# A change to a kernel

A Trainium2 kernel in Tile. Each change is traced through the code before it is run; then its result is given, and at the end why.

## The reference

~~~python
import numpy as np
def setup_inputs():
    N, E, D = 512, 65536, 1024
    return {
        "features": np.random.randn(N, D).astype(np.float32),
        "src": np.random.randint(0, N, size=(E,)).astype(np.int64),
        "dst": np.random.randint(0, N, size=(E,)).astype(np.int64),
        "w": np.random.randn(D, D).astype(np.float32),
    }
def reference(features, src, dst, w):
    N, D = features.shape
    src_feat = features[src]
    msg = src_feat @ w
    out = np.zeros((N, D), dtype=np.float32)
    np.add.at(out, dst, msg)
    return out.astype(np.float32)
import numpy as _np_drawn
_drawn = setup_inputs
def setup_inputs():
    _np_drawn.random.seed(125018694)
    return _drawn()
~~~

## The kernel

This version passes the check below.

~~~python
from contextlib import ExitStack
import concourse.bass as bass
import concourse.tile as tile
from concourse import bass_utils, mybir
from concourse._compat import with_exitstack
from concourse.masks import make_identity
F32 = mybir.dt.float32
F16 = mybir.dt.float16
BF16 = mybir.dt.bfloat16
F8 = mybir.dt.float8e5
F8E4 = mybir.dt.float8e4
I32 = mybir.dt.int32
I16 = mybir.dt.int16
Alu = mybir.AluOpType
Act = mybir.ActivationFunctionType
DR = mybir.MatmulPerfMode.DoubleRow
P = 128
N = 512
D = 1024
E = 65536
NT = E // P
NS = N // P
ND = D // P
LANES = 4
KR = 32
KU = 29
BK = 4
BT = LANES * BK
NB = NT // BT
NG = NT // LANES
WD, WS = 64, 32
NW = WS + WD
FAR = -(2.0 ** 32)
UNIT = 2.0 ** 14
CHUNKS = (32, 64, 96, 160, 160)
def count_in_full(ctx, tc, sb, ring, psum, raw, f_sb, w_sb, ident, out):
    nc = tc.nc
    ft_sb = sb.tile([P, ND, NS, P], F16, name="ft_sb")
    h_sb = sb.tile([P, NS, D], F16, name="h_sb")
    for i in range(NS):
        ps = psum.tile([P, ND, P], F16, name="ft_ps", tag="bank")
        for m in range(ND):
            nc.tensor.transpose(ps[:, m, :], f_sb[:, i, m * P : (m + 1) * P], ident[:])
        nc.vector.tensor_copy(ft_sb[:, :, i, :], ps[:])
        for h in range(2):
            ps = psum.tile([P, 512], F32, name="h_ps", tag="bank")
            for m in range(ND):
                nc.tensor.matmul(
                    ps[:], ft_sb[:, m, i, :], w_sb[:, m, h * 512 : (h + 1) * 512], start=(m == 0), stop=(m == ND - 1)
                )
            nc.vector.tensor_copy(h_sb[:, i, h * 512 : (h + 1) * 512], ps[:])
    keys = sb.tile([P, 2, NT], I16, name="keys")
    low = sb.tile([P, NT], I16, name="low")
    nc.vector.tensor_copy(keys[:, 1, :], raw[:, 0, :, 0])
    nc.vector.tensor_copy(low[:], raw[:, 1, :, 0])
    nc.vector.tensor_scalar(keys[:, 0, :], low[:], 384, None, op0=Alu.bitwise_and)
    nc.vector.tensor_scalar(low[:], low[:], 127, None, op0=Alu.bitwise_and)
    half = sb.tile([P, 2, NT], I16, name="half")
    nc.vector.tensor_scalar(half[:, 0, :], low[:], 1, None, op0=Alu.logical_shift_right)
    nc.vector.tensor_scalar(half[:, 1, :], low[:], 1, 6, op0=Alu.bitwise_and, op1=Alu.logical_shift_left)
    for a in range(2):
        nc.vector.tensor_tensor(keys[:, 0, :], keys[:, 0, :], half[:, a, :], op=Alu.add)
    W = 4
    wide = sb.tile([P, N], I16, name="wide")
    nc.gpsimd.iota(wide[:], pattern=[[1, N]], base=0, channel_multiplier=0)
    zero = sb.tile([P, N], BF16, name="zero")
    nc.vector.memset(zero[:], 0.0)
    full = [psum.tile([P, N], F32, name=f"full{i}", tag="bank") for i in range(NS)]
    for i in range(NS):
        nc.tensor.matmul(full[i][:], zero[:, 0:P], zero[:], start=True, stop=False, skip_group_check=True)
    key = sb.tile([P, 2, W], I16, name="key")
    hot = sb.tile([P, 2, W, N], BF16, name="hot")
    with tc.For_i(0, NT, W) as t:
        nc.vector.tensor_copy(key[:, 0, :], keys[:, 0, bass.ds(t, W)])
        nc.vector.tensor_copy(key[:, 1, :], keys[:, 1, bass.ds(t, W)])
        for a in range(2):
            nc.vector.tensor_tensor(
                hot[:, a],
                wide[:].unsqueeze(1).broadcast_to([P, W, N]),
                key[:, a].unsqueeze(2).broadcast_to([P, W, N]),
                op=Alu.is_equal,
            )
        for u in range(W):
            for i in range(NS):
                nc.tensor.matmul(
                    full[i][:], hot[:, 0, u, i * P : (i + 1) * P], hot[:, 1, u, :],
                    start=False, stop=False, skip_group_check=True,
                )
    whole = sb.tile([P, N], I32, name="whole")
    part = sb.tile([P, N], I32, name="part")
    c16 = sb.tile([P, 2, NS, N], F16, name="c16")
    for i in range(NS):
        nc.tensor.matmul(full[i][:], zero[:, 0:P], zero[:], start=False, stop=True, skip_group_check=True)
        nc.vector.tensor_copy(whole[:], full[i][:])
        nc.vector.tensor_scalar(part[:], whole[:], 255, None, op0=Alu.bitwise_and)
        nc.vector.tensor_copy(c16[:, 0, i, :], part[:])
        nc.vector.tensor_scalar(part[:], whole[:], 8, None, op0=Alu.logical_shift_right)
        nc.vector.tensor_copy(c16[:, 1, i, :], part[:])
    for b in range(NS):
        o_sb = ring.tile([P, D], F32, name="o_full", tag="o_sb")
        for h in range(2):
            ps = [psum.tile([P, 512], F32, name=f"part_ps{a}", tag="bank") for a in range(2)]
            for a in range(2):
                for i in range(NS):
                    nc.tensor.matmul(
                        ps[a][:], c16[:, a, i, b * P : (b + 1) * P], h_sb[:, i, h * 512 : (h + 1) * 512],
                        start=(i == 0), stop=(i == NS - 1),
                    )
            o = o_sb[:, h * 512 : (h + 1) * 512]
            nc.vector.tensor_copy(o, ps[0][:])
            nc.vector.scalar_tensor_tensor(o, ps[1][:], 256.0, o, op0=Alu.mult, op1=Alu.add)
        nc.sync.dma_start(out[b * P : (b + 1) * P, :], o_sb[:])
@with_exitstack
def kernel_body(
    ctx: ExitStack,
    tc: tile.TileContext,
    features: bass.AP,
    src: bass.AP,
    dst: bass.AP,
    w: bass.AP,
    out: bass.AP,
):
    nc = tc.nc
    sb = ctx.enter_context(tc.tile_pool(name="sb", bufs=1))
    ring = ctx.enter_context(tc.tile_pool(name="ring", bufs=4))
    acc = ctx.enter_context(tc.tile_pool(name="acc", bufs=1, space=bass.MemoryType.PSUM))
    psum = ctx.enter_context(tc.tile_pool(name="psum", bufs=7, space=bass.MemoryType.PSUM))
    def bank(name, dtype=F32, cols=512):
        return psum.tile([P, cols], dtype, name=name, tag="bank")
    order = ExitStack()
    order.enter_context(tc.manual_schedule())
    v = nc.vector
    raw = sb.tile([P, 2, NT, 4], I16, name="raw")
    src_v = src.rearrange("(p j) -> p j", p=P)
    dst_v = dst.rearrange("(p j) -> p j", p=P)
    for lo, hi in ((0, 32), (32, 128), (128, NT)):
        nc.sync.dma_start(raw[:, 0, lo:hi], dst_v[:, lo:hi].bitcast(I16))
        nc.sync.dma_start(raw[:, 1, lo:hi], src_v[:, lo:hi].bitcast(I16))
    f_sb = sb.tile([P, NS, D], F16, name="f_sb")
    w_sb = sb.tile([P, ND, D], F16, name="w_sb")
    def load_f(a):
        nc.gpsimd.dma_start(
            f_sb[64 * a : 64 * a + 64], features.rearrange("(i q a) d -> a q i d", i=NS, a=2)[a]
        )
    def load_w(h):
        nc.gpsimd.dma_start(
            w_sb[:, 4 * h : 4 * h + 4, :],
            w[512 * h : 512 * h + 512, :].rearrange("(m p) d -> p m d", p=P),
        )
    lane_row = sb.tile([P, 1], I16, name="lane_row")
    nc.gpsimd.iota(lane_row[:], pattern=[[0, 1]], base=0, channel_multiplier=1)
    ident = sb.tile([P, P], F16, name="ident")
    make_identity(nc, ident[:])
    ones = sb.tile([P, 1], F32, name="ones")
    nc.gpsimd.memset(ones[:], 1.0)
    feats = [sb.tile([P, max(CHUNKS) // BK, KR, BK], BF16, name=f"feat{a}") for a in range(2)]
    for a in range(2):
        nc.gpsimd.memset(feats[a][:, :, KU:KR, :], 0.0)
    blank = sb.tile([P, 512], BF16, name="blank")
    v.memset(blank[:], 0.0)
    junk = bank("junk")
    def warm(n):
        for _ in range(n):
            nc.tensor.matmul(junk[:], blank[:, 0:P], blank[:], start=True, stop=True)
    wkey = sb.tile([P, 3, 3], I16, name="wkey")
    codes = sb.tile([P, 3, KR], BF16, name="codes")
    code_t = sb.tile([P, 3, KR], BF16, name="code_t")
    v.memset(codes[:], 0.0)
    for j in range(2):
        v.tensor_scalar(
            wkey[:, :, j], lane_row[:].broadcast_to([P, 3]), 2 * j, 3,
            op0=Alu.logical_shift_right, op1=Alu.bitwise_and,
        )
    v.tensor_scalar(wkey[:, 0, 2:3], lane_row[:], 4, 1, op0=Alu.logical_shift_right, op1=Alu.bitwise_and)
    v.tensor_scalar(wkey[:, 1, 2:3], wkey[:, 0, 2:3], 2.0, None, op0=Alu.add)
    v.tensor_copy(wkey[:, 2, 2:3], wkey[:, 0, 2:3])
    def code(o, keys, k):
        v.tensor_scalar(o, keys, float(k), FAR, op0=Alu.not_equal, op1=Alu.mult)
    for k in range(4):
        code(codes[:, 0:2, k : k + 17 : 8], wkey[:, 0:2, :], k)
        code(codes[:, 2, 4 + k : 13 + k : 8], wkey[:, 2, 0:2], k)
        code(codes[:, 2, 20 + k : 21 + k], wkey[:, 2, 2:3], k % 2)
        v.memset(codes[:, 0:2, 24 + k : 25 + k], 60.0 * 256.0 ** k)
    v.memset(codes[:, 2, 28:29], 1.0)
    v.transpose(code_t[:].rearrange("p g w -> p (g w)"), codes[:].rearrange("p g r -> p (g r)"))
    warm(9)
    x16 = sb.tile([P, 2, NT], I16, name="x16")
    odd = sb.tile([P, NT], I16, name="odd")
    field = sb.tile([P, NT], I16, name="field")
    byte = sb.tile([P, NT], BF16, name="byte")
    todo = []
    ready = [0]
    credit = [0.0]
    def do():
        op, ns, z = todo.pop(0)
        op()
        credit[0] -= ns
        ready[0] = z or ready[0]
    def spend(ns):
        credit[0] += ns
        while todo and credit[0] >= todo[0][1]:
            do()
    def need(z):
        while ready[0] < z:
            do()
            credit[0] = max(credit[0], 0.0)
    def then(op, n, rate, z=None):
        todo.append((op, 70 + n * rate, z))
    def bits(o, x, sh, m, n):
        then(lambda: v.tensor_scalar(o, x, sh, m, op0=Alu.logical_shift_right, op1=Alu.bitwise_and), n, 0.26)
    def mac(o, a, s, b, n):
        then(lambda: v.scalar_tensor_tensor(o, a, s, b, op0=Alu.mult, op1=Alu.add), n, 1.04)
    dig = sb.tile([P, 4, 2, NT], I16, name="dig")
    rows = sb.tile([P, NG, P], BF16, name="rows")
    def prep(a, lo, n):
        c = slice(lo, lo + n)
        z = (lo + n) // BK
        feat = feats[a % 2][:, 0 : n // BK]
        def by4(x):
            return x.rearrange("p (g t) -> p g t", t=BK)
        def hot4(k):
            then(lambda: v.tensor_scalar(
                feat[:, :, k : k + 25 : 4, :].rearrange("p g j t -> p j g t"),
                dig[:].rearrange("p j a c -> p (j a) c")[:, 0:7, c].rearrange("p j (g t) -> p j g t", t=BK),
                float(k), None, op0=Alu.is_equal), 7 * n, 0.26)
        then(lambda: v.tensor_copy(x16[:, :, c], raw[:, :, c, 0]), 2 * n, 1.04)
        x, xd, xs = x16[:, :, c], x16[:, 0, c], x16[:, 1, c]
        bits(field[:, c], xs, 7, 3, n)
        bits(odd[:, c], xd, 0, 1, n)
        bits(dig[:, 0, :, c], x, 3, 3, 2 * n)
        mac(field[:, c], odd[:, c], 4.0, field[:, c], n)
        bits(dig[:, 1, :, c], x, 5, 3, 2 * n)
        then(lambda: v.tensor_scalar(byte[:, c], field[:, c], 12.0, 4.0, op0=Alu.mult, op1=Alu.add), n, 0.26)
        bits(dig[:, 2, 0, c], xd, 7, 3, n)
        bits(dig[:, 2, 1, c], xs, 0, 1, n)
        bits(dig[:, 3, :, c], x, 1, 3, 2 * n)
        for k in range(4):
            hot4(k)
        mac(feat.bitcast(I16)[:, :, 28, :], by4(dig[:, 3, 1, c]), 1024.0, by4(byte[:].bitcast(I16)[:, c]), n)
        def turn(g0, g1):
            then(lambda: v.transpose(
                rows[:, g0:g1, :].rearrange("p g e -> p (g e)").bitcast(I32),
                feat[:, g0 - lo // BK : g1 - lo // BK].rearrange("p g r t -> p (g r t)").bitcast(I32)
                .rearrange("p (g r t) -> p g t r", r=KR, t=2),
            ), 16 * 4 * (g1 - g0), 1.04, g1)
        for g0 in range(lo // BK, z, 8):
            turn(g0, min(g0 + 8, z))
    hot = [None] * NB
    def score(b):
        ps = [psum.tile([P, BK, NW], F32, name=f"score{l}", tag="bank", padded_shape=[P, BK, 128]) for l in range(LANES)]
        for k in range(BK):
            for l in range(LANES):
                r = slice(KR * l, KR * l + KU)
                nc.tensor.matmul(
                    ps[l][:, k, :], rows[r, b * BK + k, :], code_t[r].rearrange("r g w -> r (g w)"), start=True, stop=True
                )
        return ps
    def clip(b, ps):
        hot[b] = [ring.tile([P, BK, NW], I32, name=f"hot{l}", tag="hot", bufs=16) for l in range(LANES)]
        for l in range(LANES):
            if l in (() if b < 6 else (1, )):
                v.tensor_scalar(hot[b][l][:], ps[l][:], 0.0, None, op0=Alu.max)
            else:
                nc.scalar.activation(hot[b][l][:], ps[l][:], Act.Relu)
        spend((1400 if b < 6 else 800))
    cnt = acc.tile([P, 256], F32, name="cnt", tag="cnt", padded_shape=[P, 512])
    def count(b):
        for l in range(LANES):
            o8 = hot[b][l][:].rearrange("p k w -> p (k w)").bitcast(F8).rearrange("p (k c) -> p k c", k=BK)
            for k in range(0, BK, 2):
                nc.tensor.matmul(
                    cnt[:],
                    o8[:, k : k + 2, 4 * WD : 4 * NW],
                    o8[:, k : k + 2, 0 : 4 * WD],
                    start=(b == 0 and l == 0 and k == 0),
                    stop=(b == NB - 1 and l == LANES - 1 and k == BK - 2),
                    perf_mode=DR,
                )
    for a, n in enumerate(CHUNKS):
        prep(a, sum(CHUNKS[:a]), n)
    def before(b):
        return [c for c in range(NB) if min(c + 2, NB) == b]
    for b in range(NB + 1):
        for c in before(b):
            count(c)
        if b == NB:
            break
        need((b + 1) * BK)
        clip(b, score(b))
        warm((0 if b > 1 else 3 - 2 * b))
        if b == 14:
            go = sb.tile([1, 1], I16, name="go")
            nc.gpsimd.tensor_copy(go[:], x16[0:1, 0, ready[0] * BK - 1 : ready[0] * BK])
            load_f(0)
            load_f(1)
            load_w(0)
            load_w(1)
    v_i = sb.tile([P, 256], I32, name="v_i")
    v.tensor_scalar(v_i[:], cnt[:], UNIT, None, op0=Alu.mult)
    dig_i = sb.tile([P, 2, NS, 256], I32, name="dig_i")
    sums = sb.tile([P, 3], F32, name="sums")
    spare = sb.tile([P, NS * 256], BF16, name="spare")
    def digit(j, i):
        k = 3 * i + 12 * j
        if k == 21:
            v.tensor_scalar(dig_i[:, j, i, :], v_i[:], k, None, op0=Alu.logical_shift_right)
        else:
            v.tensor_scalar(dig_i[:, j, i, :], v_i[:], k, 7, op0=Alu.logical_shift_right, op1=Alu.bitwise_and)
    digit(0, 0)
    digit(0, 1)
    v.tensor_reduce(sums[:, 2:3], cnt[:], axis=mybir.AxisListType.X, op=Alu.max)
    for i in range(2, NS):
        digit(0, i)
    for i in range(NS):
        digit(1, i)
    v.tensor_scalar(sums[:, 2:3], sums[:, 2:3], 2.0**24 / UNIT, 2.0**20, op0=Alu.is_ge, op1=Alu.mult)
    for j in range(2):
        nc.scalar.activation(
            spare[:], dig_i[:, j].rearrange("p i c -> p (i c)"), Act.Copy, accum_out=sums[:, j : j + 1]
        )
    at_ps = [bank(f"at{m}") for m in range(ND - 1)]
    at_ps.append(acc.tile([P, 512], F32, name="at_last", tag="cnt"))
    at_sb = sb.tile([P, ND, 2, 256], F16, name="at_sb")
    for j in range(2):
        c = slice(256 * j, 256 * j + 256)
        for i in range(NS):
            for m in range(ND):
                nc.tensor.matmul(
                    at_ps[m][:, c], f_sb[:, i, m * P : (m + 1) * P], dig_i[:, j, i, :].bitcast(F8E4)[:, 0::4],
                    start=(i == 0), stop=(i == NS - 1),
                )
        for m in range(ND):
            if m % 2:
                v.tensor_scalar(at_sb[:, m, j, :], at_ps[m][:, c], 2.0**9, None, op0=Alu.mult)
            else:
                nc.scalar.activation(at_sb[:, m, j, :], at_ps[m][:, c], Act.Copy, scale=2.0**9)
    out_v = out.rearrange("(b p two) d -> two b p d", p=P, two=2)
    flag = sb.tile([1, 1], I32, name="flag")
    rs = sb.tile([P, 1], F32, name="rs")
    v.tensor_reduce(rs[:], sums[:], axis=mybir.AxisListType.X, op=Alu.add)
    for n, (j, b) in enumerate(((0, 0), (0, 1), (1, 0), (1, 1))):
        o_sb = ring.tile([P, D], F32, name="o_sb", tag="o_sb")
        for lo, hi in ((0, 512), (512, 1024)) if n < 3 else ((0, 512), (512, 768), (768, 1024)):
            ps = bank("o_ps", cols=hi - lo) if hi - lo == 512 else psum.tile(
                [P, hi - lo], F32, name="o_half", tag="bank", padded_shape=[P, 512])
            for m in range(ND):
                nc.tensor.matmul(
                    ps[:], at_sb[:, m, j, b * P : (b + 1) * P], w_sb[:, m, lo:hi], start=(m == 0), stop=(m == ND - 1)
                )
            if hi - lo == 512:
                (nc.scalar.copy if lo == 0 else v.tensor_copy)(o_sb[:, lo:hi], ps[:])
                nc.sync.dma_start(out_v[j, b, :, lo:hi], o_sb[:, lo:hi])
            else:
                mid = (lo + hi) // 2
                nc.scalar.copy(o_sb[:, lo:mid], ps[:, 0 : mid - lo])
                nc.scalar.dma_start(out_v[j, b, :, lo:mid], o_sb[:, lo:mid])
                v.tensor_copy(o_sb[:, mid:hi], ps[:, mid - lo :])
                nc.sync.dma_start(out_v[j, b, :, mid:hi], o_sb[:, mid:hi])
        if n == 0:
            tot_ps = psum.tile([1, 1], F32, name="tot_ps", tag="bank", padded_shape=[P, 512])
            nc.tensor.matmul(tot_ps[:], rs[:], ones[:], start=True, stop=True)
            v.tensor_scalar(flag[:], tot_ps[:], float(E), None, op0=Alu.not_equal)
    order.close()
    over = nc.values_load(flag[0:1, 0:1], min_val=0, max_val=1)
    with tc.If(over > 0):
        count_in_full(ctx, tc, sb, ring, psum, raw, f_sb, w_sb, ident, out)
_INS = ['features', 'src', 'dst', 'w']
_OUTS = [((512, 1024), 'float32')]
def kernel(**inputs):
    import numpy as _np
    import concourse.bacc as _bacc
    import concourse.tile as _tile
    from concourse import mybir as _mybir
    from concourse.bass_utils import run_bass_kernel_spmd as _run
    nc = _bacc.Bacc("TRN2", target_bir_lowering=False, num_devices=1)
    arrays, args = {}, []
    for name in _INS:
        a = _np.ascontiguousarray(inputs[name])
        if a.dtype.kind in "iu":
            a = a.astype(_np.int64)
        arrays[f"in_{name}_dram"] = a
        args.append(nc.dram_tensor(f"in_{name}_dram", a.shape, _mybir.dt.from_np(a.dtype), kind="ExternalInput").ap())
    for i, (shape, dtype) in enumerate(_OUTS):
        dt = _mybir.dt.from_np(_np.dtype(dtype))
        args.append(nc.dram_tensor(f"out_{i}_dram", shape, dt, kind="ExternalOutput").ap())
    with _tile.TileContext(nc) as tc:
        kernel_body(tc, *args)
    r = _run(nc, [arrays], core_ids=[0])
    got = tuple(r.results[0][f"out_{i}_dram"] for i in range(len(_OUTS)))
    return got[0]
~~~

## The check

Each version is built for the chip and then run in the instruction-level simulator with its race detector on. The run must end, and the outputs must be finite and agree with the reference within bounds. A version can fail by a data race, a semaphore race, a deadlock, NaN or inf, wrong values, a read of memory that it has not written, or a refusal by the build. The simulator fills memory that was never written with NaN and refuses most reads of bytes that still belong to an earlier tile. Tile gives a tile its slot at its first write; tiles of one tag take their slots in the order in which the code first writes them, while other ready work may be reordered; a deadlock over slots is found when the kernel is built.

## Change 1, to the kernel above

~~~diff
--- before.py
+++ after.py
@@ -33,8 +33,10 @@
 FAR = -(2.0 ** 32)
 UNIT = 2.0 ** 14
 CHUNKS = (32, 64, 96, 160, 160)
-def count_in_full(ctx, tc, sb, ring, psum, raw, f_sb, w_sb, ident, out):
+def count_in_full(ctx, tc, sb, ring, psum, raw, f_sb, w_sb, out):
     nc = tc.nc
+    ident = sb.tile([P, P], F16, name="ident")
+    make_identity(nc, ident[:])
     ft_sb = sb.tile([P, ND, NS, P], F16, name="ft_sb")
     h_sb = sb.tile([P, NS, D], F16, name="h_sb")
     for i in range(NS):
@@ -97,7 +99,7 @@
         nc.vector.tensor_scalar(part[:], whole[:], 8, None, op0=Alu.logical_shift_right)
         nc.vector.tensor_copy(c16[:, 1, i, :], part[:])
     for b in range(NS):
-        o_sb = ring.tile([P, D], F32, name="o_full", tag="o_sb")
+        o_sb = ring.tile([P, D], F32, name="o_full", tag="o_full", bufs=1)
         for h in range(2):
             ps = [psum.tile([P, 512], F32, name=f"part_ps{a}", tag="bank") for a in range(2)]
             for a in range(2):
@@ -135,7 +137,7 @@
     dst_v = dst.rearrange("(p j) -> p j", p=P)
     for lo, hi in ((0, 32), (32, 128), (128, NT)):
         nc.sync.dma_start(raw[:, 0, lo:hi], dst_v[:, lo:hi].bitcast(I16))
-        nc.sync.dma_start(raw[:, 1, lo:hi], src_v[:, lo:hi].bitcast(I16))
+        (nc.scalar if lo == 0 else nc.sync).dma_start(raw[:, 1, lo:hi], src_v[:, lo:hi].bitcast(I16))
     f_sb = sb.tile([P, NS, D], F16, name="f_sb")
     w_sb = sb.tile([P, ND, D], F16, name="w_sb")
     def load_f(a):
@@ -147,43 +149,38 @@
             w_sb[:, 4 * h : 4 * h + 4, :],
             w[512 * h : 512 * h + 512, :].rearrange("(m p) d -> p m d", p=P),
         )
-    lane_row = sb.tile([P, 1], I16, name="lane_row")
-    nc.gpsimd.iota(lane_row[:], pattern=[[0, 1]], base=0, channel_multiplier=1)
-    ident = sb.tile([P, P], F16, name="ident")
-    make_identity(nc, ident[:])
+    word = sb.tile([P, 3], I16, name="word")
+    for l in range(LANES):
+        nc.gpsimd.iota(word[KR * l : KR * l + KR, :], pattern=[[KR, 3]], base=0, channel_multiplier=1)
+    codes = sb.tile([P, 3, KR], BF16, name="codes")
+    nc.gpsimd.memset(codes[:], 0.0)
+    for k in range(4):
+        nc.gpsimd.memset(codes[:, 0:2, 24 + k : 25 + k], 60.0 * 256.0 ** k)
+    nc.gpsimd.memset(codes[:, 2, 28:29], 1.0)
     ones = sb.tile([P, 1], F32, name="ones")
     nc.gpsimd.memset(ones[:], 1.0)
     feats = [sb.tile([P, max(CHUNKS) // BK, KR, BK], BF16, name=f"feat{a}") for a in range(2)]
     for a in range(2):
         nc.gpsimd.memset(feats[a][:, :, KU:KR, :], 0.0)
-    blank = sb.tile([P, 512], BF16, name="blank")
+    blank = sb.tile([P, P], BF16, name="blank")
     v.memset(blank[:], 0.0)
     junk = bank("junk")
     def warm(n):
         for _ in range(n):
-            nc.tensor.matmul(junk[:], blank[:, 0:P], blank[:], start=True, stop=True)
+            nc.tensor.matmul(
+                junk[:], blank[:], blank[:].unsqueeze(1).broadcast_to([P, 4, P]), start=True, stop=True
+            )
     wkey = sb.tile([P, 3, 3], I16, name="wkey")
-    codes = sb.tile([P, 3, KR], BF16, name="codes")
     code_t = sb.tile([P, 3, KR], BF16, name="code_t")
-    v.memset(codes[:], 0.0)
-    for j in range(2):
+    for j in range(3):
         v.tensor_scalar(
-            wkey[:, :, j], lane_row[:].broadcast_to([P, 3]), 2 * j, 3,
-            op0=Alu.logical_shift_right, op1=Alu.bitwise_and,
+            wkey[:, :, j], word[:], 2 * j, 3, op0=Alu.logical_shift_right, op1=Alu.bitwise_and
         )
-    v.tensor_scalar(wkey[:, 0, 2:3], lane_row[:], 4, 1, op0=Alu.logical_shift_right, op1=Alu.bitwise_and)
-    v.tensor_scalar(wkey[:, 1, 2:3], wkey[:, 0, 2:3], 2.0, None, op0=Alu.add)
-    v.tensor_copy(wkey[:, 2, 2:3], wkey[:, 0, 2:3])
-    def code(o, keys, k):
-        v.tensor_scalar(o, keys, float(k), FAR, op0=Alu.not_equal, op1=Alu.mult)
     for k in range(4):
-        code(codes[:, 0:2, k : k + 17 : 8], wkey[:, 0:2, :], k)
-        code(codes[:, 2, 4 + k : 13 + k : 8], wkey[:, 2, 0:2], k)
-        code(codes[:, 2, 20 + k : 21 + k], wkey[:, 2, 2:3], k % 2)
-        v.memset(codes[:, 0:2, 24 + k : 25 + k], 60.0 * 256.0 ** k)
-    v.memset(codes[:, 2, 28:29], 1.0)
+        for o, g in ((codes[:, 0:2, k : k + 17 : 8], slice(0, 2)), (codes[:, 2, 4 + k : 21 + k : 8], 2)):
+            v.tensor_scalar(o, wkey[:, g], float(k), FAR, op0=Alu.not_equal, op1=Alu.mult)
     v.transpose(code_t[:].rearrange("p g w -> p (g w)"), codes[:].rearrange("p g r -> p (g r)"))
-    warm(9)
+    warm(8)
     x16 = sb.tile([P, 2, NT], I16, name="x16")
     odd = sb.tile([P, NT], I16, name="odd")
     field = sb.tile([P, NT], I16, name="field")
@@ -218,33 +215,38 @@
         feat = feats[a % 2][:, 0 : n // BK]
         def by4(x):
             return x.rearrange("p (g t) -> p g t", t=BK)
-        def hot4(k):
-            then(lambda: v.tensor_scalar(
-                feat[:, :, k : k + 25 : 4, :].rearrange("p g j t -> p j g t"),
-                dig[:].rearrange("p j a c -> p (j a) c")[:, 0:7, c].rearrange("p j (g t) -> p j g t", t=BK),
-                float(k), None, op0=Alu.is_equal), 7 * n, 0.26)
+        def hot4(k, on_act=False):
+            o = feat[:, :, k : k + 25 : 4, :].rearrange("p g j t -> p j g t")
+            d = dig[:].rearrange("p j a c -> p (j a) c")[:, 0:7, c].rearrange("p j (g t) -> p j g t", t=BK)
+            if on_act:
+                then(lambda: nc.scalar.activation(o, d, Act.Relu, scale=-1.0, bias=1.0), 0, 0.0)
+            else:
+                then(lambda: v.tensor_scalar(o, d, float(k), None, op0=Alu.is_equal), 7 * n, 0.26)
         then(lambda: v.tensor_copy(x16[:, :, c], raw[:, :, c, 0]), 2 * n, 1.04)
         x, xd, xs = x16[:, :, c], x16[:, 0, c], x16[:, 1, c]
-        bits(field[:, c], xs, 7, 3, n)
-        bits(odd[:, c], xd, 0, 1, n)
         bits(dig[:, 0, :, c], x, 3, 3, 2 * n)
-        mac(field[:, c], odd[:, c], 4.0, field[:, c], n)
         bits(dig[:, 1, :, c], x, 5, 3, 2 * n)
-        then(lambda: v.tensor_scalar(byte[:, c], field[:, c], 12.0, 4.0, op0=Alu.mult, op1=Alu.add), n, 0.26)
         bits(dig[:, 2, 0, c], xd, 7, 3, n)
         bits(dig[:, 2, 1, c], xs, 0, 1, n)
         bits(dig[:, 3, :, c], x, 1, 3, 2 * n)
-        for k in range(4):
-            hot4(k)
+        bits(field[:, c], xs, 7, 3, n)
+        bits(odd[:, c], xd, 0, 1, n)
+        hot4(0, on_act=a == 0)
+        mac(field[:, c], odd[:, c], 4.0, field[:, c], n)
+        hot4(1)
+        then(lambda: v.tensor_scalar(byte[:, c], field[:, c], 12.0, 4.0, op0=Alu.mult, op1=Alu.add), n, 0.26)
+        hot4(2)
         mac(feat.bitcast(I16)[:, :, 28, :], by4(dig[:, 3, 1, c]), 1024.0, by4(byte[:].bitcast(I16)[:, c]), n)
+        hot4(3)
         def turn(g0, g1):
             then(lambda: v.transpose(
                 rows[:, g0:g1, :].rearrange("p g e -> p (g e)").bitcast(I32),
                 feat[:, g0 - lo // BK : g1 - lo // BK].rearrange("p g r t -> p (g r t)").bitcast(I32)
                 .rearrange("p (g r t) -> p g t r", r=KR, t=2),
             ), 16 * 4 * (g1 - g0), 1.04, g1)
-        for g0 in range(lo // BK, z, 8):
-            turn(g0, min(g0 + 8, z))
+        step = 4 if a == 0 else 8
+        for g0 in range(lo // BK, z, step):
+            turn(g0, min(g0 + step, z))
     hot = [None] * NB
     def score(b):
         ps = [psum.tile([P, BK, NW], F32, name=f"score{l}", tag="bank", padded_shape=[P, BK, 128]) for l in range(LANES)]
@@ -296,17 +298,18 @@
             load_w(0)
             load_w(1)
     v_i = sb.tile([P, 256], I32, name="v_i")
-    v.tensor_scalar(v_i[:], cnt[:], UNIT, None, op0=Alu.mult)
     dig_i = sb.tile([P, 2, NS, 256], I32, name="dig_i")
     sums = sb.tile([P, 3], F32, name="sums")
     spare = sb.tile([P, NS * 256], BF16, name="spare")
-    def digit(j, i):
+    def digit(j, i, c=slice(0, 256)):
         k = 3 * i + 12 * j
         if k == 21:
-            v.tensor_scalar(dig_i[:, j, i, :], v_i[:], k, None, op0=Alu.logical_shift_right)
+            v.tensor_scalar(dig_i[:, j, i, c], v_i[:, c], k, None, op0=Alu.logical_shift_right)
         else:
-            v.tensor_scalar(dig_i[:, j, i, :], v_i[:], k, 7, op0=Alu.logical_shift_right, op1=Alu.bitwise_and)
-    digit(0, 0)
+            v.tensor_scalar(dig_i[:, j, i, c], v_i[:, c], k, 7, op0=Alu.logical_shift_right, op1=Alu.bitwise_and)
+    for c in (slice(0, P), slice(P, 256)):
+        v.tensor_scalar(v_i[:, c], cnt[:, c], UNIT, None, op0=Alu.mult)
+        digit(0, 0, c)
     digit(0, 1)
     v.tensor_reduce(sums[:, 2:3], cnt[:], axis=mybir.AxisListType.X, op=Alu.max)
     for i in range(2, NS):
@@ -324,11 +327,13 @@
     for j in range(2):
         c = slice(256 * j, 256 * j + 256)
         for i in range(NS):
-            for m in range(ND):
-                nc.tensor.matmul(
-                    at_ps[m][:, c], f_sb[:, i, m * P : (m + 1) * P], dig_i[:, j, i, :].bitcast(F8E4)[:, 0::4],
-                    start=(i == 0), stop=(i == NS - 1),
-                )
+            for lo, hi in ((0, P), (P, 256)) if i == j == 0 else ((0, 256),):
+                for m in range(ND):
+                    nc.tensor.matmul(
+                        at_ps[m][:, 256 * j + lo : 256 * j + hi], f_sb[:, i, m * P : (m + 1) * P],
+                        dig_i[:, j, i, lo:hi].bitcast(F8E4)[:, 0::4],
+                        start=(i == 0), stop=(i == NS - 1), skip_group_check=(j == 0),
+                    )
         for m in range(ND):
             if m % 2:
                 v.tensor_scalar(at_sb[:, m, j, :], at_ps[m][:, c], 2.0**9, None, op0=Alu.mult)
@@ -339,23 +344,16 @@
     rs = sb.tile([P, 1], F32, name="rs")
     v.tensor_reduce(rs[:], sums[:], axis=mybir.AxisListType.X, op=Alu.add)
     for n, (j, b) in enumerate(((0, 0), (0, 1), (1, 0), (1, 1))):
-        o_sb = ring.tile([P, D], F32, name="o_sb", tag="o_sb")
-        for lo, hi in ((0, 512), (512, 1024)) if n < 3 else ((0, 512), (512, 768), (768, 1024)):
-            ps = bank("o_ps", cols=hi - lo) if hi - lo == 512 else psum.tile(
-                [P, hi - lo], F32, name="o_half", tag="bank", padded_shape=[P, 512])
+        for lo, hi in ((0, 512), (512, 1024)) if n < 3 else ((0, 512), (512, 768), (768, 896), (896, 1024)):
+            ps = psum.tile([P, hi - lo], F32, name="o_ps", tag="bank", padded_shape=[P, 512])
             for m in range(ND):
                 nc.tensor.matmul(
                     ps[:], at_sb[:, m, j, b * P : (b + 1) * P], w_sb[:, m, lo:hi], start=(m == 0), stop=(m == ND - 1)
                 )
-            if hi - lo == 512:
-                (nc.scalar.copy if lo == 0 else v.tensor_copy)(o_sb[:, lo:hi], ps[:])
-                nc.sync.dma_start(out_v[j, b, :, lo:hi], o_sb[:, lo:hi])
-            else:
-                mid = (lo + hi) // 2
-                nc.scalar.copy(o_sb[:, lo:mid], ps[:, 0 : mid - lo])
-                nc.scalar.dma_start(out_v[j, b, :, lo:mid], o_sb[:, lo:mid])
-                v.tensor_copy(o_sb[:, mid:hi], ps[:, mid - lo :])
-                nc.sync.dma_start(out_v[j, b, :, mid:hi], o_sb[:, mid:hi])
+            o_sb = ring.tile([P, hi - lo], F32, name="o_sb", tag="o_sb", bufs=6, padded_shape=[P, 512])
+            on_act = lo in (0, 768)
+            (nc.scalar.copy if on_act else v.tensor_copy)(o_sb[:], ps[:])
+            (nc.scalar if lo == 768 else nc.sync).dma_start(out_v[j, b, :, lo:hi], o_sb[:])
         if n == 0:
             tot_ps = psum.tile([1, 1], F32, name="tot_ps", tag="bank", padded_shape=[P, 512])
             nc.tensor.matmul(tot_ps[:], rs[:], ones[:], start=True, stop=True)
@@ -363,7 +361,7 @@
     order.close()
     over = nc.values_load(flag[0:1, 0:1], min_val=0, max_val=1)
     with tc.If(over > 0):
-        count_in_full(ctx, tc, sb, ring, psum, raw, f_sb, w_sb, ident, out)
+        count_in_full(ctx, tc, sb, ring, psum, raw, f_sb, w_sb, out)
 _INS = ['features', 'src', 'dst', 'w']
 _OUTS = [((512, 1024), 'float32')]
 def kernel(**inputs):
~~~

### Trace

1. The diff, in order.
 - `count_in_full` builds its own `ident` (sb, 256 B).
 - `o_full` gets tag `o_full`, bufs=1.
 - The first `src` load moves to the ACT queue.
 - `lane_row` becomes `word` [128,3], filled by four iotas. The `codes` memsets move to GpSimd.
 - `blank` shrinks to [128,128] with a broadcast moving operand. `wkey`/`codes` are computed in fewer instructions, and `warm(9)` becomes 8.
 - `prep` is reordered, `hot4(0)` goes to ACT for chunk 0, and `turn` uses step 4 for chunk 0.
 - `v_i` and digit (0,0) are made in two halves.
 - The `at_ps` matmuls for i=j=0 are split in two column halves, with `skip_group_check`.
 - The output tail uses `o_sb` of up to 512 columns with bufs=6, and its last block is cut into 512, 256, 128, 128.

2. `ident`: its remaining reader is the transpose in `count_in_full`. `make_identity(nc, ident[:])` now precedes that within the same body, so the name and bytes are written before the read. `f_sb` and `raw` still arrive as arguments.

3. SBUF space: ring `o_sb` was 4 x 4096 = 16384 B. It is now 6 x 2048 + 4096 (`o_full`) = 16384 B. `blank` falls by 768 B. No growth.

4. The load on `nc.scalar`: it writes `raw[:, 1, 0:32]`, disjoint from the other five pieces. The reader `v.tensor_copy(x16[:, :, c], raw[:, :, c, 0])` needs both queues, and Tile emits the waits per tile access. It is a plain copy, which HWDGE on ACT may do.

5. Does `word` give the old keys? Each iota covers 32 partitions, so with the channel counted from the slice start word[p,g] = 32g + p%32.
 - j=0 and j=1 take bits 0-3, as before.
 - j=2 for g=0 gives bit4. For g=1 it is (32+r)>>4 & 3 = 2+bit4. For g=2 it is 4+bit4, masked to bit4.
 - The old values were bit4, bit4+2 and bit4. Equal.

6. `codes`: `4 + k : 21 + k : 8` gives columns 4+k, 12+k, 20+k, three elements against `wkey[:, 2]` of [128,3]. The old code used `k % 2` in column 20+k, and the new one uses k. Columns 22 and 23 are now always FAR. Do they meet a nonzero feature? Rows 20..23 are the one-hot of `dig[:, 2, 1]`, made with `bits(dig[:, 2, 1, c], xs, 0, 1, n)`, which is 0 or 1. Rows 22 and 23 are therefore 0, and 0 times a finite FAR is 0. The GpSimd constants occupy columns 24..27 and 28, disjoint from the vector writes, and the full memset precedes them all. Harmless.

7. `warm`: stationary [128,128], moving [128,4,128] with a zero middle step, so 512 columns into one bank. The elements match `junk`'s 512, and a repeated read is an ordinary access pattern. The builder's shape comparison is not printed. The data are zeros that `v.memset(blank[:], 0.0)` wrote.

8. `hot4` on ACT: relu(1 - d) for d = 0,1,2,3 gives 1,0,0,0, equal to is_equal with 0. `o` is [128,7,8,4] in SBUF and `d` has the same shape. The bias 1.0 is a float. Rows 0,4,..,24 are written by ACT and the others by DVE, disjoint. The transpose reads the tile after ACT through Tile's dependency. `field`, `odd`, the mac, then `byte` come before the row-28 mac that reads `byte`, so every value is ready.

9. `turn` with step 4: the first trip writes rows 0:4 and marks ready=4, the second rows 4:8 and ready=8. `need((b+1)*4)` asks for 4 at b=0 and 8 at b=1, and `score(b)` reads groups 4b..4b+3. Chunk 1 starts at group 8 with 16 groups, two turns of 8. The last chunk has 40 groups, five turns. Each 4-group turn moves 4*2*32 = 256 words to 4*64 = 256 words. Counts agree.

10. Digit halves: c = 0:128 then 128:256. `v_i[:, c]` is written, then `digit(0, 0, c)` reads it. `digit(0, 1)` runs after both. `cnt` is still read by the max reduce before `at_last` takes its slot under tag `cnt`.

11. The `at_ps` matmuls, j=0. Bank m is one 2 KiB bank, 512 fp32.
 - i=0, lo=0: m=0..7 write columns 0:128 with `start=(i == 0)` true. The bits of columns 0:128 become set.
 - i=0, lo=128: m=0..7 write columns 128:256, and `start=(i == 0)` is true again.

 What does the second start do to columns 0:128? The Trainium skill's PSUM page states that a `first_mm` matmul clears the written bits over the whole 2 KiB bank on the quadrants it writes, leaving the data. All 128 partitions are written, so all four quadrants are cleared. Columns 0:128 keep their i=0 product, but with bits clear. Only 128:256 are set.

12. i=1, j=0: one matmul over 0:256 with start false. Columns 128:256 have the bit set and add. Columns 0:128 have it clear, so they overwrite, and the i=0 product is lost. i=2 and i=3 then add. Final: columns 0:128 hold the sum over i=1,2,3, and columns 128:256 the sum over i=0..3.

13. Does anything close this? Both halves land in the same tile `at_ps[m]`, and no matmul for the same bank restores the sum. PE order makes it certain, since matmuls complete in program order. `skip_group_check=(j == 0)` only silences the group check. The j=1 start falls on columns 256:512 after the j=0 group is finished, so nothing more is lost there.

14. Size of the effect: `at_sb[:, m, 0, 0:128]` feeds block (j,b) = (0,0) of the output, 128 rows. Those rows miss the contribution of the 128 feature rows in `f_sb[:, 0]`, about a quarter of the edges. The values are finite but far off. `flag` comes from `sums`, made from `dig_i` and `cnt`, which are right, so the fallback does not run and rewrite `out`.

15. Tail: n=3 has pieces 512, 256, 128, 128. There are 3*2+4 = 10 `o_sb` tiles in 6 slots, each released by its DMA, and all later writes come after earlier readers in program order. `ps` is padded to a bank. Each copy fills its whole tile before its DMA reads it. `on_act` picks lo 0 or 768. Clean.

16. Ranking: no race, slot cycle or space fault appears. Residual doubts are the broadcast moving operand and the float bias. The certain fault is the second `start` in each bank at i=j=0, which drops the first partial sum of columns 0:128. The forecast is a run that ends with finite, wrong rows.

Verdict before the run: it gives wrong values (chance of passing: 5 in 100).

### Result

The version gave wrong values.

~~~text
output 0 (512, 1024): relative error 2.484e-01 (under 2e-2 is asked for); farthest at (186, 167): -506.2712097167969 for -1511.9383544921875
~~~

## Trying a fix

Steps 11 to 14 found this fault. Row 186 is j=0, b=0, p=93 of `out_v`, inside the damaged block. One quarter of the feature rows missing from one quarter of the output rows gives about sqrt(1/16) = 0.25, against the printed 2.484e-01.

~~~diff
--- before.py
+++ after.py
@@ -333,5 +333,5 @@
                         at_ps[m][:, 256 * j + lo : 256 * j + hi], f_sb[:, i, m * P : (m + 1) * P],
                         dig_i[:, j, i, lo:hi].bitcast(F8E4)[:, 0::4],
-                        start=(i == 0), stop=(i == NS - 1), skip_group_check=(j == 0),
+                        start=(i == 0 and lo == 0), stop=(i == NS - 1), skip_group_check=(j == 0),
                     )
         for m in range(ND):
~~~

In each bank the start on columns 0:128 clears the bits of the whole bank, so the later matmul without a start overwrites columns 128:256 and leaves the first half intact. At i=1 all 256 columns add. For j=1 `lo` is 0, so its start is unchanged. The new reliance is on TensorE order within one bank, which the queue keeps. The broadcast `blank` operand and float bias already built and ran. Chance of passing: 95 in 100.

The patched version passed the check.

The run confirms that one start per bank for the j=0 group restores the sums; the patched version was not run on a chip. The patch cures the fault. It gives up nothing of the change: both column halves and `skip_group_check` stay, and no order is added. At j=1 `lo` is 0, so that start is the same as before. The printed code shows no other place to mend.

## Why change 1 failed

The deciding rule is the one that step 11 takes from the Trainium skill's PSUM page: a start belongs to the whole bank and the quadrants written, not to the columns it names. Before the change a single start over 256 columns opened each group, and the j=1 start came after the j=0 group had ended. A chip would be harmed too: the page measures this loss on trn2, with no error raised.

The trace in hindsight. The forecast was right. Steps 11 and 12 decided it, and step 14 placed the loss. Recounted: 6 x 2048 + 4096 = 16384 B in step 3, 4 x 64 = 256 words per turn in step 9, and 3 x 2 + 4 = 10 tiles in step 15. Step 7 left the builder's shape check on the broadcast moving operand open, and step 16 kept that and the float bias as doubts. The results settle both for build and simulator, since the patched version leaves those lines alone and passes. Chip behaviour: not run.

To carry over. When accumulating matmuls share a PSUM bank and quadrant, as the column halves do here, count the starts per bank and quadrant: a second start before an earlier sum is complete makes that sum's next matmul without a start overwrite its partial sum.
